# A change to a kernel

A Trainium2 kernel in raw Bass. Each change is traced through the code before it is run; then its result is given, and at the end why.

## The inputs

From the reference program:

~~~python
D_MODEL = 1024
BATCH = 1
SEQ = 256
DEPTH = 2
N_A_LAYERS = DEPTH // 2
N_B_LAYERS = DEPTH - N_A_LAYERS
HEAD_DIM = 64
RWKV_HEADS = D_MODEL // HEAD_DIM
DECAY_LORA = 64
AAA_LORA = 64
GATE_LORA = 160
ATTN_HEADS = D_MODEL // HEAD_DIM
KV_HEADS = 4
GROUP = ATTN_HEADS // KV_HEADS
WINDOW = 128
BLOCK = 128
D_FF = 2816
CONV_WIDTH = 3
RMS_EPS = 1e-6
GN_EPS = 64e-5
NEG_INF = -1e30
N_MIXERS = 2
CHUNK = 128
GMLP_WIDTH = 2 * D_MODEL
GMLP_GROUPS = 8
GMLP_GROUP_DIM = GMLP_WIDTH // GMLP_GROUPS
FOX_HEAD_DIM = 64
FOX_HEADS = D_MODEL // FOX_HEAD_DIM
FOX_WIDTH = FOX_HEADS * FOX_HEAD_DIM
Q_BLOCK = 128
D_FF_2 = 4 * D_MODEL
N_GMLP = (DEPTH + 1) // 2
N_FOX = DEPTH // 2
LN_EPS = 1e-5
_drawn_inputs = setup_inputs
def setup_inputs(seed=0):
    out = dict(first_inputs(seed))
    for name, value in second_inputs(seed + 1).items():
        if name != "x":
            out[name + "_2"] = value
    return out
def setup_inputs(seed=0):
    import zlib
    import numpy as np
    out = dict(_drawn_inputs(seed))
    spreads = {}
    factors = {'w_decay1': 8.0,
     'w_decay2': 8.0,
     'sinks': 5.565,
     'conv_b': 3.408,
     'gmlp_ln_g_2': 8.0,
     'gmlp_ln_b_2': 8.0,
     'fox_q_g_2': 30.947,
     'fox_k_g_2': 33.54,
     'mix_norm_g_2': 5.824,
     'mlp_norm_g_2': 3.805}
    for name, (base, spread) in spreads.items():
        noise = np.random.default_rng([zlib.crc32(name.encode()), seed]).standard_normal(out[name].shape)
        drawn = base * np.exp(spread * noise) if base else spread * noise
        out[name] = __import__('jax').numpy.asarray(drawn.astype(out[name].dtype))
    for name, factor in factors.items():
        out[name] = (out[name] * factor).astype(out[name].dtype)
    return out
~~~

## The kernel

This version passes the check below. Parts that the changes do not touch are left out, as marked.

~~~python
from contextlib import ExitStack
import concourse.bass as bass
from concourse import mybir
ACT = mybir.ActivationFunctionType
ALU = mybir.AluOpType
F32 = mybir.dt.float32
F32R = mybir.dt.float32r
AXX = mybir.AxisListType.X
P = 128
T = 256
NT = T // P
D = 1024
NF = D // P
# ... lines 14 to 95 left out
def build(nc, A, out):
# ... lines 97 to 103 left out
    with ExitStack() as ctx:
# ... lines 105 to 113 left out
        xn_hi = sb("xn_hi", [P, NF, T], F32R)
        xn_lo = sb("xn_lo", [P, NF, T], F32R)
        xm_hi = sb("xm_hi", [P, NF, T], F32R)
# ... lines 117 to 131 left out
        def S(off, n=2048):
            return sc_[:, off:off + n]
        def bank(b, n=512, off=0):
            return ps[:, 512 * b + off:512 * b + off + n]
        def acc(tok, half=None, base=0):
# ... lines 137 to 226 left out
        xhi_done = sem("xhi_done")
        xlo_done = sem("xlo_done")
# ... lines 229 to 350 left out
        def mm(o, l, r, start, stop):
            return nc.tensor.matmul(o, l, r, start=start, stop=stop, skip_group_check=True)
# ... lines 353 to 377 left out
        def d_last_pair(pe, m, lhi, llo, base=0):
            for tok in range(NT):
                t = slice(P * tok, P * tok + P)
                for j in range(2):
# ... lines 382 to 393 left out
                    elif j == 1:
# ... lines 395 to 407 left out
        def _(sp):
            for n in range(NT):
                sp.dma_start(x_sb[:, n, :], A["x"][0][P * n:P * n + P, :]).then_inc(x_in[n], 16)
            def load(n, i=None):
# ... lines 412 to 429 left out
                elif s[0] == "D":
# ... lines 431 to 433 left out
                elif s[0] == "DK":
                    sp.dma_start(dst.rearrange("p (t c) -> p t c", c=512),
                                 s[1][s[2]:s[2] + 512, :].rearrange("(t p) c -> p t c", p=P)).then_inc(done, 16)
                elif s[0] == "L1A":
# ... lines 438 to 441 left out
                elif s[0] == "L1G":
                    sp.dma_start(dst[:, 0:1280].rearrange("p (k c) -> p k c", c=160),
                                 A["g1"][0].rearrange("(k p) c -> p k c", p=P)).then_inc(done, 16)
                elif s[0] == "L2":
                    sp.dma_start(dst[0:64, 0:1024], A["w_decay2"][0]).then_inc(done, 16)
                    sp.dma_start(dst[64:128, 0:1024], A["a2"][0]).then_inc(done, 16)
                elif s[0] == "G2":
# ... lines 449 to 477 left out
        def _(pool):
# ... lines 479 to 524 left out
                keep(maskSC[:, k, :], [[1, P]], 0, -1)
            for k in (1, 3):
                keep(maskSC[:, k, :], [[1, P]], -1, -1)
            b16 = maskSC[:, 1, :].rearrange("p (b r) -> p b r", r=16)
            keep(b16, [[-16, 8], [0, 16]], 0, 1)
            keep(maskA[:, 0, :], [[-1, P]], -1, 1)
            d16 = maskA[:, 0, :].rearrange("p (b r) -> p b r", r=16)
            keep(d16, [[16, 8], [0, 16]], 15, -1)
            o16 = maskA[:, 1, :].rearrange("p (b r) -> p b r", r=16)
            keep(o16, [[-16, 8], [0, 16]], -16, 1)
            pool.sem_inc(built, 1)
            pool.wait_ge(tr_done, 4)
            head_selectors()
            pool.sem_inc(heads_built, 1)
            def row(dst, src, s):
                n = src.shape[-1]
                pool.dma_start(dst, src.to_broadcast([P, n])).then_inc(s, 16)
            g = A["norm_g"]
            row(gb[:, 0, :], g[0, 1:2, :], gb_in[0])
            row(gb[:, 1, :], A["gn_g"][0:1, :], gb_in[1])
            row(gb[:, 2, :], A["gn_b"][0:1, :], gb_in[2])
            pool.wait_ge(k_done, 1)
            nc.gpsimd.tensor_tensor(S(S_W), S(S_R), S(S_K), ALU.mult).then_inc(rk_done, 1)
            pool.wait_ge(ee_done, 1)
            nc.gpsimd.tensor_tensor(S(S_R), S(S_R), S(S_X), ALU.mult).then_inc(rdec_done, 1)
            pool.wait_ge(x_ready, 1)
            row(gb[:, 1, :], g[0, 3:4, :], gb_in[1])
            row(gb[:, 0, :], g[1, 1:2, :], gb_in[0])
            row(gb[:, 2, :], g[1, 3:4, :], gb_in[2])
            pool.wait_ge(tr_done, 4 * 3)
            kz = S(W_KZ).rearrange("p (g u t) -> p g u t", u=2, t=T)
            step(nc.gpsimd.memset(kz[0:64, :, 1, :], 0.0))
            step(nc.gpsimd.memset(kz[64:128, :, 0, :], 0.0))
            pool.sem_inc(kz_built, 1)
            step(nc.gpsimd.memset(S(AT_MASK, 384), 0.0))
            for o in (0, 256):
                keep(S(AT_MASK + o, P), [[-1, P]], 0, 1, fill=-1e30)
            keep(S(AT_MASK + 128, P), [[1, P]], -1, -1, fill=-1e30)
            pool.dma_start(S(AT_SINK, H), A["sinks"][0:1, :].to_broadcast([P, H])).then_inc(aux_in, 16)
            pool.sem_inc(mask_done, 1)
            pool.wait_ge(x_ready, 4)
            pool.dma_start(S(G_W, 1024).rearrange("p (g s) -> p g s", s=P),
                           A["gmlp_w_s_2"][0].rearrange("g t s -> t g s")).then_inc(aux_in, 16)
            pool.dma_start(S(G_BS, 1024)[0:1, :], A["gmlp_b_s_2"].rearrange("a g t -> a (g t)"))\
                .then_inc(aux_in, 16)
            pool.dma_start(S(G_LG, 2048), A["gmlp_ln_g_2"][0:1, :].to_broadcast([P, 2048])).then_inc(aux_in, 16)
            pool.dma_start(S(G_LB, 2048), A["gmlp_ln_b_2"][0:1, :].to_broadcast([P, 2048])).then_inc(aux_in, 16)
            pool.wait_ge(tr_done, 4 * 7)
            pool.dma_start(S(F_WF, 128).rearrange("p (k h) -> p k h", h=H),
                           A["fox_w_in_2"][0].rearrange("(k p) c -> p k c", p=P)[:, :, 4096:4112])\
                .then_inc(aux_in, 16)
            bf = A["fox_b_f_2"].rearrange("a (j u) -> u j a", u=2)
            for u in range(2):
                pool.dma_start(S(F_BF, 1)[8 * u:8 * u + 8, :], bf[u], allow_slow_non_contiguous=True)\
                    .then_inc(aux_in, 16)
            pool.wait_ge(aux_in, 16 * 8)
            nc.gpsimd.tensor_copy(S(F_WP, 128).rearrange("p (k u j) -> p k u j", u=2, j=8),
                                  S(F_WF, 128).rearrange("p (k j u) -> p k u j", u=2, j=8)).then_inc(wf_done, 1)
            pool.wait_ge(wf_done, 1)
            qz, kz = fox_z(F_QZ), fox_z(F_KZ)
            for z, fill in ((kz, 0.0), (qz, 1.0)):
                if fill:
                    pool.wait_ge(tr_done, 4 * 8)
                step(nc.gpsimd.memset(z[0:64, :, 1, :], fill))
                step(nc.gpsimd.memset(z[64:128, :, 0, :], fill))
            pool.sem_inc(kz_built, 1)
            step(nc.gpsimd.memset(S(AT_MASK, 384), 0.0))
            for o in (0, 256):
                keep(S(AT_MASK + o, P), [[-1, P]], 0, 1, fill=-3e38)
            pool.sem_inc(mask_done, 1)
            pool.wait_ge(cum_done, 1)
            for u in range(2):
                pool.dma_start(kz[64 * (1 - u):64 * (1 - u) + 1, :, u, :],
                               S(F_CUM, T)[8 * u:8 * u + 8, :]).then_inc(cum_in, 16)
        @block.tensor
        def _(pe):
            def transposes(e, src):
                for b in range(4):
                    for f in range(2):
                        for tok in range(NT):
# ... lines 605 to 612 stand in the diff
                            pe.wait_ge(xs_done, 3 * n + 3)
                        for f in range(2):
                            c = (2 * b + f) * P
# ... lines 616 to 621 stand in the diff
                    if q == 1 and between is not None:
                        between()
                    if q0 + q >= 4:
                        pe.wait_ge(proj_done, q0 + q - 3)
                    for j in range(2):
                        u_unit(pe, m0 + 2 * q + j, bank(4 + (q0 + q) % 4, T, T * j), mhi, mlo,
                                      first_split=first_split if q == 0 and j == 0 else None,
                                      split_done=split_done)
            def vectors(groups, b):
                for k, g in enumerate(groups):
                    rows = VEC_ROWS[g]
                    last = nc.tensor.transpose(bank(b, rows, P * k), stg[0:rows, g, :], ident[0:rows, 0:rows])
                last.then_inc(vec_ps, 1)
            def head_sums(sq, b):
                for f in range(NF):
                    last = mm(bank(b, T)[0:H, :], head_cols[:, f, :], sq[:, f, :], f == 0, f == NF - 1)
                last.then_inc(fsum_ps, 1)
            def spread(row, b0, done):
                for b in range(4):
                    for t in range(2):
                        last = mm(bank(b0 + b, T, T * t), head_rows[:, 2 * b + t, :], row, True, True)
                    last.then_inc(done, 1)
            pe.wait_ge(built, 1)
            pe.wait_ge(gains_in, 32)
            vectors([0], 4)
            norm(0, 0)
            pe.wait_ge(vec_done, 1)
            proj("r", 0, xn_hi, xn_lo, first_split=0, split_done=rlo_done)
            pe.wait_ge(consts_in, 16 * NCONST)
            pe.wait_ge(hT_done, 8)
            vectors([1, 2, 3, 4], 2)
            pe.wait_ge(mixlo_done, 2)
            proj("k", 4, xm_hi, xm_lo)
            pe.wait_ge(proj_done, 8)
            pe.wait_ge(heads_built, 1)
            head_sums(f3(S(S_W)), 3)
            l1a, l1g, l2 = (raw[:, n % RAW, :] for n in special[0:3])
            mixes = [f3(S(S_MA)), f3(S(S_MB))]
            pe.wait_ge(landed[special[0] % RAW], landed_at(special[0]))
            for j in range(2):
                pe.wait_ge(mix_done, 4 + j)
                for k in range(NF):
                    last = mm(bank(j, T)[64 * j:64 * j + 64, :], l1a[:, 128 * k + 64 * j:128 * k + 64 * j + 64],
                              mixes[j][:, k, :], k == 0, k == NF - 1)
                last.then_inc(lora_ps, 1)
            pe.wait_ge(landed[special[1] % RAW], landed_at(special[1]))
            pe.wait_ge(mix_done, 6)
            pe.wait_ge(vec_done, 2)
            pe.wait_ge(ksum_done, 1)
            for c0, c1 in ((0, 128), (128, 160)):
                for k in range(NF):
                    last = mm(bank(2 + c0 // 128, T)[0:c1 - c0, :], l1g[:, 160 * k + c0:160 * k + c1],
                              mixes[0][:, k, :], k == 0, k == NF - 1)
                last.then_inc(lora_ps, 1)
            pe.wait_ge(landed[special[2] % RAW], landed_at(special[2]))
            for j in range(2):
                pe.wait_ge(lora_done, j + 1)
                for q in range(4):
                    pe.wait_ge(proj_done, 8 + 4 * j + q - 3)
                    for t in range(2):
                        f = 2 * q + t
                        hj = slice(64 * j, 64 * j + 64)
                        last = mm(bank(4 + q, T, T * t), l2[hj, P * f:P * f + P], lh[hj, :], True, True)
                    last.then_inc(lora2_ps, 1)
            pe.wait_ge(krecip_done, 1)
            pe.wait_ge(proj_done, 16)
            spread(k_norm, 4, core_ps)
            pe.wait_ge(mixlo_done, 3)
            pe.wait_ge(lora_done, 4)
            d_gemm(pe, "v", xn_hi, xn_lo)
            pe.wait_ge(rk_done, 1)
            pe.wait_ge(moved[0], 1)
            rk = f3(S(S_W))
            for tok in range(NT):
                for f in range(NF):
                    last = mm(bank(4, 2, 16 * tok + 2 * f), rk[:, f, P * tok:P * tok + P], rks[:, f, :], True, True)
            last.then_inc(core_ps, 1)
            pe.wait_ge(ops_done, 1)
            pe.wait_ge(rdec_done, 1)
            pe.wait_ge(v_done, 2)
# ... lines 702 to 709 left out
            def core(quad, g, name):
# ... lines 711 to 725 left out
                elif name == "a":
                    fence(mm(o[:, 0:128], at_[0:64, :], bt[0:64, :], True, True))
                    last = mm(o[:, 128:256], at_[64:128, :], bt[64:128, :], True, True)
                else:
# ... lines 730 to 737 left out
                    for u in range(2):
# ... lines 739 to 748 left out
                        elif name == "a4":
                            mm(two[0], p1[:, 1, :], p1[:, 0, :], True, True)
                            last = mm(two[1], p1[:, 0, :], p1[:, 1, :], True, True)
                        elif name == "x1":
                            last = mm(o1, p1[:, 0, :], X, True, True)
                        elif name == "a8":
                            last = mm(o1, p2[:, 1, :], p2[:, 0, :], True, True)
                        elif name == "x2":
                            last = mm(o1, p2[:, 0, :], X, True, True)
                        elif name == "x3":
                            last = mm(o1, A8, X, True, True)
                        elif name == "rhs":
                            last = mm(o[:, 64 * u:64 * u + 64], AakT, V, True, c == 0)
                        elif name == "m":
                            mm(two[0], X, Ao, True, True)
                            last = mm(two[1], Ao, X, True, True)
                        elif name == "m2":
                            mm(two[0], p1[:, 1, :], p1[:, 0, :], True, True)
                            last = mm(two[1], p1[:, 0, :], p1[:, 1, :], True, True)
                        elif name == "m4":
                            last = mm(o1, p2[:, 0, :], p2[:, 1, :], True, True)
                        elif name == "w0":
                            last = mm(o[:, 64 * u:64 * u + 64], X, B["W0"][:, u, :], True, True)
                        elif name in ("w1", "w2", "w3"):
                            l, r = {"w1": (A8, "W1"), "w2": (p2[:, 1, :], "W2"), "w3": (p1[:, 1, :], "W3")}[name]
                            last = mm(o[:, 64 * u:64 * u + 64], l, B[r][:, u, :], True, True)
                        elif name == "y":
# ... lines 776 to 786 left out
                        elif name == "tok":
                            last = nc.tensor.transpose(o[:, 128 * u:128 * u + 128], (bt, kt_)[u], ident[:, :])
                        elif name == "state":
# ... lines 790 to 809 left out
            d_gemm(pe, "o", xn_hi, xn_lo, by_token=True)
            def conv_ffn(l, split):
                m0, HP0 = unit0(at[f"ffn{l}"]), l * NP1
                def up(p, i=None):
                    k = 0 if i is None else 2 * i
                    m = m0 if p == 0 else m0 + 4 + 6 * (p - 1) if p < NP1 - 1 else m0 + 6 * NP1 - 10
                    for part in range(2):
                        if p >= 2:
                            pe.wait_ge(tap_done, 2 * k + 2 * (HP0 + p) - 3 + part)
                        for j in range(2):
                            u_unit(pe, m + 2 * part + j, bank(4 + 2 * (p % 2) + part, T, T * j),
                                   xn_hi, xn_lo, i, split if p == 0 and part == 0 and j == 0 else None)
                def down(q, i=None):
# ... lines 823 to 825 left out
                    if q == NP1 - 1:
                        d_last_pair(pe, m, hid(xm_hi, b), hid(xm_lo, b))
                        return
                    for j in range(2):
                        d_unit(pe, m + j, hid(xm_hi, b)[:, j, :], hid(xm_lo, b)[:, j, :],
# ... lines 831 to 848 left out
            for e in range(4):
# ... lines 850 to 852 left out
                for j in range(2):
                    k = 2 * e + j
                    for tok in range(NT):
                        t, o = slice(P * tok, P * tok + P), bank(4 + tok)
                        mm(o, xm_hi[:, k, t], wh[:, j, :], k == 0, False)
                        mm(o, xm_hi[:, k, t], wl[:, j, :], False, False)
# ... lines 859 to 870 left out
            proj("q", 18, xn_hi, xn_lo, first_split=24, between=swa_keys)
            def attention(a, name, q, k, v):
# ... lines 873 to 913 left out
                d_gemm(pe, name, xn_hi, xn_lo, base=4, before=before, by_token=True)
# ... lines 915 to 931 left out
            for h in range(2):
                if h == 1:
                    pe.wait_ge(gv_done, 2)
                for k in range(NF):
                    d_unit(pe, m + 8 * h + k, xn_hi[:, k, :], xn_lo[:, k, :], k == 0, k == NF - 1)
# ... lines 937 to 941 left out
            for p in range(NPG + 1):
                if p < NPG:
# ... lines 944 to 946 left out
                    for j in range(2):
                        u_unit(pe, m + j, bank(4 + p % 2, T, T * j), xn_hi, xn_lo)
# ... lines 949 to 959 left out
                if p >= 1:
# ... lines 961 to 963 left out
                    if q == NPG - 1:
                        d_last_pair(pe, m, hid(xm_hi, q % 3), hid(xm_lo, q % 3))
                        continue
                    for j in range(2):
                        d_unit(pe, m + j, hid(xm_hi, q % 3)[:, j, :], hid(xm_lo, q % 3)[:, j, :],
                               q == 0 and j == 0, False)
            def mlp(l, split):
                m0, HP0 = unit0(at[f"mlp{l}"]), 2 * NP1 + NPG + l * NP2
                def up(p, i=None):
# ... lines 973 to 975 left out
                    for j in range(2):
                        u_unit(pe, m + j, bank(4 + p % 3, T, T * j), xn_hi, xn_lo, i,
                               split if p == 0 and j == 0 else None)
                def down(q, i=None):
                    pe.wait_ge(hlo_done, (0 if i is None else 3 * i) + HP0 + q + 1)
                    m = m0 + 4 + 4 * q if q < NP2 - 3 else m0 + 4 * NP2 - 6 + 2 * (q - NP2 + 3)
                    if q == NP2 - 1:
                        d_last_pair(pe, m, hid(xm_hi, q % 3), hid(xm_lo, q % 3))
                        return
                    for j in range(2):
                        d_unit(pe, m + j, hid(xm_hi, q % 3)[:, j, :], hid(xm_lo, q % 3)[:, j, :],
# ... lines 987 to 1031 left out
            d_gemm(pe, "fk", xn_hi, xn_lo, base=4, before=before_fk)
            pe.wait_ge(flog_ev, 1)
            d_gemm(pe, "fq", xn_hi, xn_lo, before=before_fq)
            pe.wait_ge(fz_done, 8)
            d_gemm(pe, "fg", xn_hi, xn_lo, base=4, before=before_fg)
            pe.wait_ge(fz_done, 16)
            d_gemm(pe, "fv", xn_hi, xn_lo)
# ... lines 1039 to 1047 left out
        def _(act):
# ... lines 1049 to 1096 left out
            def split_x(s, e, g, dst=xn_hi):
# ... lines 1098 to 1105 left out
            def proj(name, dst, pairs=4, scale=1.0, func=ACT.Copy, between=None, squares=None,
                     square_cols=None):
                m0 = unit0(at[name])
                for q in range(pairs):
# ... lines 1110 to 1117 left out
                    elif squares is not None:
# ... lines 1119 to 1138 left out
            for f in range(NF):
                act.wait_ge(rmix_done, f + 1)
                A_(xn_hi[:, f, :], f3(S(S_MA))[:, f, :], ACT.Copy).then_inc(rhi_done, 1)
# ... lines 1142 to 1146 left out
            proj("r", f3(S(S_R)), between=lambda: mixhi(1, S_MB, xm_hi))
            act.wait_ge(vec_done, 2)
            proj("k", f3(S(S_K)), squares=f3(S(S_W)), square_cols=V_KK, between=lambda: mixhi(2, S_MA, xn_hi))
# ... lines 1150 to 1189 left out
            for k, (quad, g, name) in enumerate(stages):
# ... lines 1191 to 1197 left out
                elif name in ("a8", "m4"):
                    ins = A_(B["A8"], o[:, 0:256].rearrange("p (u t) -> p u t", t=P), ACT.Copy)
                elif name in ("rhs", "w0"):
                    ins = A_(B["W0" if name == "rhs" else "W1"], o[:, 0:128].rearrange("p (u t) -> p u t", t=HD),
                             ACT.Copy)
                elif name == "tok":
# ... lines 1204 to 1218 left out
            def conv_ffn(l):
# ... lines 1220 to 1238 left out
                def hid_hi(q, i=None):
# ... lines 1240 to 1243 left out
                    A_(hid(xm_hi, ffn_buf(q)), S(C_H, 512).rearrange("p (f t) -> p f t", t=T), ACT.Copy)\
# ... lines 1245 to 1267 left out
            split_x(2, 3, V_KVG, xm_hi)
            split_x(3, 3, V_NORM + 32, xn_hi)
# ... lines 1270 to 1287 left out
            def attention(a, name, fox):
                N0, m0 = 16 * a, unit0(at[name])
                st = S(AT_ST, 160).rearrange("p (h k) -> p h k", k=10)
                def half_hi(s):
                    for b in range(2):
                        act.wait_ge(att_ot, 4 * a + 2 * s + b + 1)
                        f = 4 * s + 2 * b
                        A_(xn_hi[:, f:f + 2, :], f3(bank(2 * s + b)), ACT.Copy).then_inc(att_ohi, 1)
# ... lines 1296 to 1330 left out
            for p in range(NPG + 1):
# ... lines 1332 to 1345 left out
                A_(hid(xm_hi, q % 3), S(C_H, 512).rearrange("p (f t) -> p f t", t=T), ACT.Copy).then_inc(hhi_done, 1)
                upto(u0 + 7 if p < NPG else u0 + 3)
            def mlp(l):
# ... lines 1349 to 1355 left out
                def hid_hi(q, i=None):
# ... lines 1357 to 1359 left out
                    A_(hid(xm_hi, q % 3), S(C_H, 512).rearrange("p (f t) -> p f t", t=T), ACT.Copy)\
# ... lines 1361 to 1432 left out
        def _(dve):
# ... lines 1434 to 1461 left out
            def split_x(s, g, hi=xn_hi, lo=xn_lo):
# ... lines 1463 to 1509 left out
            for f in range(NF):
                dve.wait_ge(rhi_done, f + 1)
                TT(xn_lo[:, f, :], f3(S(S_MA))[:, f, :], xn_hi[:, f, :].bitcast(F32), ALU.subtract)\
# ... lines 1513 to 1520 left out
            mixlo(1, S_MB, xm_hi, xm_lo)
# ... lines 1522 to 1527 left out
            mixlo(2, S_MA, xn_hi, xn_lo)
# ... lines 1529 to 1586 left out
            for k, (quad, g, name) in enumerate(stages):
# ... lines 1588 to 1595 left out
                elif name == "a":
# ... lines 1597 to 1601 left out
                elif name in ("x1", "x2", "x3"):
# ... lines 1603 to 1681 left out
            def hid_lo(HP, buf, k):
                dve.wait_ge(hhi_done, k + HP + 1)
                TT(hid(xm_lo, buf), S(C_H, 512).rearrange("p (f t) -> p f t", t=T), hid(xm_hi, buf).bitcast(F32),
# ... lines 1685 to 1688 left out
            split_x(2, V_KVG, xm_hi, xm_lo)
# ... lines 1690 to 1696 left out
            def attention(a, name, fox):
# ... lines 1698 to 1716 left out
                def half_lo(s):
                    for b in range(2):
                        dve.wait_ge(att_ohi, 4 * a + 2 * s + b + 1)
                        f = 4 * s + 2 * b
                        TT(xn_lo[:, f:f + 2, :], f3(bank(2 * s + b)), xn_hi[:, f:f + 2, :].bitcast(F32),
# ... lines 1722 to 1828 left out
            TT(S(F_V), xn_hi[:, :, :].bitcast(F32).rearrange("p f t -> p (f t)"),
# ... lines 1830 to 1901 left out
~~~

## The check

Each version is built for the chip and then run in the instruction-level simulator with its race detector on. The run must end, and the outputs must be finite and agree with the reference within bounds. A version can fail by a data race, a semaphore race, a deadlock, NaN or inf, wrong values, a read of memory that it has not written, or a refusal by the build. The simulator fills memory that was never written with NaN and refuses most reads of bytes that still belong to an earlier tile.

## Change 1, to the kernel above

~~~diff
--- before.py
+++ after.py
@@ -605,8 +605,16 @@
                             c = (2 * b + f) * P
                             last = nc.tensor.transpose(bank(b, P, T * f + P * tok), src[:, tok, c:c + P], ident[:, :])
                     last.then_inc(tr_done, 1)
+            def keep_busy(n, count):
+                held = xn_hi if n == 2 else xm_hi
+                for _ in range(count):
+                    mm(bank(7, T), held[:, 0, 0:P], held[:, 1, :], True, True)
             def norm(n, e):
                 for tok in range(NT):
+                    if n >= 1 and tok == 1:
+                        keep_busy(n, 4)
+                    elif n >= 1 and n not in (3, 7):
+                        keep_busy(n, 36 if n <= 4 else 16)
                     pe.wait_ge(xs_done, 3 * n + tok + 1)
                     for b in range(4):
                         if tok == 1 and b == 2:
@@ -616,6 +624,8 @@
                             last = nc.tensor.transpose(bank(b, P, T * f + P * tok), xs[:, tok, c:c + P], ident[:, :])
                         if tok == 1:
                             last.then_inc(tr_done, 1)
+                if n >= 1 and n != 2:
+                    keep_busy(n, 5)
             def proj(name, q0, mhi, mlo, pairs=4, first_split=None, split_done=xlo_done, between=None):
                 m0 = unit0(at[name])
                 for q in range(pairs):
~~~

### Trace

1. Hunk 1 adds `keep_busy(n, count)`: `count` matmuls into `bank(7, T)`, stationary `held[:, 0, 0:P]`, moving `held[:, 1, :]`, with `held` being `xn_hi` at n=2 and `xm_hi` otherwise. In `norm`, 36 or 16 of them run before tok 0 (skipped for n=0, 3, 7), and 4 before tok 1 for every n>=1. Hunk 2 adds 5 after the loops for n>=1 except n=2. No wait or increment changes.

2. Operands. `xm_hi` and `xn_hi` are `[P, NF, T]` in F32R. The stationary part is 128x128 and the moving part 128x256; the output is 256 fp32 columns, 1 KiB of a 2 KiB bank. Both operands already feed `mm` in this dtype, and `start=True, stop=True` overwrites, so no sum accumulates there. The form is legal.

3. Is `held` written before its first read? At n=1, `mixhi(1, S_MB, xm_hi)` filled `xm_hi`, and `proj("k", 4, xm_hi, xm_lo)` read it on the same PE queue. At n=2, `xn_hi` held the operand of the first FFN's `up`. Neither read meets fresh NaN.

4. Can ACT overwrite `held` during a filler? At n=1 the next printed writes of `xm_hi` are the hidden units, `A_(hid(xm_hi, ffn_buf(q)), ...)`, whose data come from `up`, issued after the tail fillers. The split after norm 1 targets the default `xn_hi`, so five tail reads of `xm_hi` do not touch it.

5. n=2 differs: `split_x(2, 3, V_KVG, xm_hi)` and then `split_x(3, 3, V_NORM + 32, xn_hi)` write both buffers from the same transposes. The tail is skipped there. Head and tok-1 fillers precede the tok-1 transposes whose `last.then_inc(tr_done, 1)` releases the splits. The Trainium skill's TensorE page says MATMULs start and complete in program order, so those increments follow the filler reads.

6. Bank 7 at n=1 and n=2. FFN `up` uses `bank(4 + 2 * (p % 2) + part)`. With 11 pairs of 256 in D_FF=2816, the last pair p=10 uses banks 4 and 5, and p=9 uses 6 and 7. The down of the last pair comes after its hidden unit, so pair 9 has been evacuated by then. The norm-1 tail is followed by `up` p=1, part 1, a restarting write of bank 7 on the same queue.

7. n=4 to n=6. Norm 4 follows the second conv FFN, as step 6. `mlp` uses `bank(4 + p % 3, ...)`, banks 4 to 6; the printed gMLP `u_unit` calls use `bank(4 + p % 2, ...)`. Neither leaves bank 7 live from its printed pair loop. After norm 6, `d_gemm(pe, "fk", ..., base=4)` writes bank 7 later on the same queue. Some gMLP and Fox lines are left out.

8. n=3 and n=7 are the sharp case. Attention ends with `d_gemm(pe, name, xn_hi, xn_lo, base=4, before=before, by_token=True)`, so banks 4 to 7 hold the result, with bank 7 presumably in token 1's half. Head fillers are excluded, but the 4 before tok 1 are not. They run after `pe.wait_ge(xs_done, 3 * n + 1)` alone. Has the residual read of bank 7 finished then?

9. The DVE residual lines are left out. The unchanged `norm` gives evidence: after that same wait, tok 0 transposes write all of banks 0 to 3. After the base-0 `d_gemm(pe, "o", ..., by_token=True)`, token 1's half sits in banks 2 and 3. The printed norm has no later wait before those writes, so that first `xs_done` appears to imply both tokens' residuals were read. If attention uses the same norm order, bank 7 is free at 3n+1 too. This rests on the shared structure, not on a printed DVE line.

10. Tail at n=3 and n=7: by then `xs_done` 3n+3 has been met, so the normalised token 1 exists and its bank 7 inputs have been read. At n=3 the next pair's writes into bank 7 are by PE.

11. No semaphore moves, so no deadlock or semaphore race is added. The filler values are overwritten before any printed reader. The riskiest access is the tok-1 filler into bank 7 at n=3 and n=7, closed by `pe.wait_ge(xs_done, 3 * n + tok + 1)` through the inference above; if that fails, a data race comes first. The forecast is a pass.

Verdict before the run: it passes the check (chance of passing: 69 in 100).

### Result

The version passed the check. It also gave the right result on a Trainium2 chip.

## Why change 1 passed

A near version failed with a data race:

~~~text
RaceCondition: Single-core race (core 0)
WRITE(xn_hi) without proper synchronization with prior op READ(xn_hi) which is PE instruction #2959, but this WRITE is only synchronized with PE instructions through #2954.
Prior Instruction I-4034 :  PE Matmult out=[dt.float32@ps_set+3584:[[4096, 128], [1, 256]]] in=[dt.float32r@xn_hi_set+256:[[2048, 128], [1, 256]], dt.float32r@xn_hi_set:[[2048, 128], [1, 128]]] start_tensor_calc=True stop_tensor_calc=True tile_size=(128, 128) tile_position=(0, 0) 
[cut]
~~~

From that version to this one:

~~~diff
--- before.py
+++ after.py
@@ -625,5 +625,5 @@
                         if tok == 1:
                             last.then_inc(tr_done, 1)
-                if n >= 1:
+                if n >= 1 and n != 2:
                     keep_busy(n, 5)
             def proj(name, q0, mhi, mlo, pairs=4, first_split=None, split_done=xlo_done, between=None):
~~~

The place where this could most easily break is the tail filler, `keep_busy(n, 5)`. It is issued after the tok-1 transposes whose `last.then_inc(tr_done, 1)` is what lets the other engines go on, so that increment says nothing about the tail reads. At n=2 `held` is `xn_hi`, and that norm's splits write both buffers: `split_x(2, 3, V_KVG, xm_hi)` and `split_x(3, 3, V_NORM + 32, xn_hi)`. The line that keeps it right is `if n >= 1 and n != 2:`.

The near version had `if n >= 1:`. Its message names a PE matmul reading `xn_hi` at offset 0 with 128 columns and at +256 with 256 columns. Those are `held[:, 0, 0:P]` and `held[:, 1, :]`, and the output at 3584 is bank 7 (512 * 7). The write was ordered only through PE #2954, and the read is #2959, five later, which fits the fifth tail filler after the last transpose. The writing instruction is cut; likely it is the ACT split into `xn_hi`.

The other norms hold `xm_hi`, while the default split target is `xn_hi`, so their tails do not meet that write. Head and tok-1 fillers at n=2 precede the incrementing transposes on PE. The rule comes from the message and the code: a read issued after the last increment is not covered by it.

The trace in hindsight. Step 5 decided it: it set the skipped n=2 tail against the two splits and put the remaining fillers before the `tr_done` increments. Step 4 gave the matching reason for n=1. Steps 8 and 9 rested on left-out DVE lines: that `bank(7, T)` is already read at `xs_done` 3n+1 for n=3 and n=7 was inferred from the unchanged transposes into banks 0 to 3. The pass settles that doubt for the checker, and the right result on the chip agrees, though one run does not prove the ordering. Step 7 also left some gMLP and Fox lines unseen; the pass shows no conflict there in the simulator.

To carry over. When filler matmuls that read a live buffer are added after the last semaphore increment of a phase, check for each phase whether the engine released by that increment writes the buffer; a queue's earlier increment does not cover later reads.
